# A change to a kernel

A Trainium2 kernel in raw Bass. Each change is traced through the code before it is run; then its result is given, and at the end why.

## The inputs

From the reference program:

~~~python
D_MODEL = 1024
BATCH = 1
SEQ = 256
DEPTH = 2
DEC_BATCH = 8
DEC_SEQ = 4
PAST_LEN = 256
PAGE_SIZE = 128
N_HEADS = 8
HEAD_DIM = D_MODEL // N_HEADS
IDX_HEADS = 8
IDX_DIM = 64
IDX_TOPK = 256
IDX_QBLOCK = 64
ATTN_SCALE = HEAD_DIM ** -0.5
ATTN_SPLITS = (N_HEADS * HEAD_DIM,
               2 * N_HEADS * HEAD_DIM,
               3 * N_HEADS * HEAD_DIM,
               3 * N_HEADS * HEAD_DIM + IDX_HEADS * IDX_DIM,
               3 * N_HEADS * HEAD_DIM + IDX_HEADS * IDX_DIM + IDX_DIM)
ATTN_IN = 3 * N_HEADS * HEAD_DIM + IDX_HEADS * IDX_DIM + IDX_DIM + IDX_HEADS
GM_CHUNK = 128
GM_WIDTH = D_MODEL
GM_GROUPS = 8
GM_GROUP_DIM = GM_WIDTH // GM_GROUPS
D_FF = 2816
N_EXPERTS = 8
TOP_K_EXPERTS = 2
D_FF_EXPERT = 3584
N_ATTN_LAYERS = (DEPTH + 1) // 2
N_GMLP_LAYERS = DEPTH // 2
EPS = 1e-6
NEG = -1e30
kernel_name = 'dsa_gmlp_hybrid_step'
~~~

The reference program's inputs, by name, type and shape:

~~~text
x_prompt: float32 [1, 256, 1024]
x_sample: float32 [8, 4, 1024]
cache_k: float32 [1, 20, 128, 8, 128]
cache_v: float32 [1, 20, 128, 8, 128]
cache_kidx: float32 [1, 20, 128, 64]
page_table: int32 [8, 2]
norm_mix: float32 [2, 1024]
norm_ffn: float32 [2, 1024]
attn_w_in: float32 [1, 1024, 3656]
attn_g_q: float32 [1, 128]
attn_g_k: float32 [1, 128]
attn_g_kidx: float32 [1, 64]
attn_w_out: float32 [1, 1024, 1024]
gm_w_in: float32 [1, 1024, 2048]
gm_ln_g: float32 [1, 1024]
gm_ln_b: float32 [1, 1024]
gm_w_s: float32 [1, 8, 128, 128]
gm_b_s: float32 [1, 8, 128]
gm_w_out: float32 [1, 1024, 1024]
ffn_w_gate: float32 [1, 1024, 2816]
ffn_w_up: float32 [1, 1024, 2816]
ffn_w_down: float32 [1, 2816, 1024]
moe_w_router: float32 [1, 1024, 8]
moe_w_gate: float32 [1, 8, 1024, 3584]
moe_w_up: float32 [1, 8, 1024, 3584]
moe_w_down: float32 [1, 8, 3584, 1024]
~~~

## The kernel

This version passes the check below. Parts that the changes do not touch are left out, as marked.

~~~python
import itertools
from contextlib import ExitStack
import concourse.bass as bass
from concourse import mybir
from concourse.alu_op_type import AluOpType as ALU
F32 = mybir.dt.float32
F32R = mybir.dt.float32r
I32 = mybir.dt.int32
ACT = mybir.ActivationFunctionType
AX = mybir.AxisListType
P = 128
D = 1024
KD = D // P
NP = 256
NSEQ, TS = 8, 4
NS = NSEQ * TS
T = NP + NS
ROWS = [P, P, NS]
H, HD = 8, 128
# ... lines 20 to 26 left out
E = 8
CH = 512
NCH = DFE // CH
# ... lines 30 to 39 left out
QU = 4
WRING = 4
NV = 5
WD = 3
# ... lines 44 to 55 left out
class Bank:
# ... lines 57 to 59 left out
    def add(self, name, consumer):
        self.index[name] = len(self.order)
        self.order.append(consumer)
    def ap(self, name):
        return self.banks[self.index[name] % len(self.banks)]
    def full(self, name):
        return self.full_sem, self.index[name] + 1
    def freed(self, name):
        n = self.index[name]
        who = self.order[n]
        return self.freed_sem[who], self.order[:n + 1].count(who)
    def free_sem(self, name):
        return self.freed_sem[self.order[self.index[name]]]
    def room(self, engine, name):
        n = self.index[name] - len(self.banks)
        if n >= 0:
            who = self.order[n]
            engine.wait_ge(self.freed_sem[who], self.order[:n + 1].count(who))
def build(nc, a, out):
    ctx = ExitStack()
    def sem(name):
        return ctx.enter_context(nc.semaphore(name))
    def sb(name, shape, dt=F32, stack=None):
        return (stack or ctx).enter_context(nc.sbuf_tensor(name, shape, dt))
    def both(name, shape, stack=None):
        with ExitStack() as under:
            bits12 = sb(name + "_r", shape, F32R, stack=under)
        return sb(name, shape, stack=stack), bits12
# ... lines 88 to 95 left out
    assert IH * T + NSEQ * NS + T + 2 * WS + 2 * NS * IH <= SLOT
# ... lines 97 to 99 left out
    ones = sb("ones", [P, P])
    upper = sb("upper", [P, P])
    iota = sb("iota", [P, P])
    epst = sb("epst", [P, 1])
    trunk = ExitStack()
    xT = sb("xT", [P, KD, T], stack=trunk)
    hT, hT_r = both("hT", [P, KD, T], trunk)
    bmask = sb("bmask", [NS, NSEQ], stack=trunk)
# ... lines 108 to 113 stand in the diff
    under.close()
    tok = sb("tok", [P, 3, D], stack=early)
    vmask3 = sb("vmask3", [NS, TS, NSEQ], stack=early)
    vmask = sb("vmask", [NS, TS], stack=early)
    selm = sb("selm", [P, 2, NS], stack=early)
# ... lines 119 to 161 left out
    pt_i = sb("pt_i", [1, NSEQ * PAGES], I32, stack=early)
    pair_sel = sb("pair_sel", [P, H, 2 * TS], stack=early)
    kipT = sb("kipT", [P, NSEQ * PAGES, P], stack=early)
    kip = sb("kip", [P, NSEQ * PAGES, 2, ID], stack=early)
    early.close()
    dense = ExitStack()
    wd = sb("wd", [P, WD, 1024], F32R, stack=dense)
    hL, hL_r = both("hL", [P, KD, T], dense)
    ffn = ExitStack()
# ... lines 171 to 176 stand in the diff
    gu = sb("gu", [P, KD, T], stack=gm)
    lng = sb("lng", [P, D], stack=gm)
    lnb = sb("lnb", [P, D], stack=gm)
    wsr = sb("wsr", [P, 8, P], stack=gm)
    wsT = sb("wsT", [P, 8, P], stack=gm)
    wsS = sb("wsS", [NS, 8, NS], stack=gm)
    wst4 = sb("wst4", [NS, 8, TS], stack=gm)
    bsb = sb("bsb", [P, 8, P], stack=gm)
    bn = sb("bn", [P, 3, 12], stack=gm)
    mv = sb("mv", [P, 3, 4], stack=gm)
    gm.close()
    dense.close()
    trunk.close()
# ... lines 190 to 229 left out
    a_full, a_act, a_dve = sem("a_full"), sem("a_act"), sem("a_dve")
    b_full, b_act, b_dve = sem("b_full"), sem("b_act"), sem("b_dve")
    A = Bank(banks[0:6], a_full, {"act": a_act, "dve": a_dve})
    B = Bank(banks[6:8], b_full, {"act": b_act, "dve": b_dve})
    w_in = [sem(f"w_in{i}") for i in range(RING)]
    x_in = [sem(f"x_in{i}") for i in range(3)]
    par_in, pt_in, kip_in, gm_in, wr_in, ws_in = (sem(n) for n in
        ("par_in", "pt_in", "kip_in", "gm_in", "wr_in", "ws_in"))
    const, zeros, chain, achain, pchain = (sem(n) for n in ("const", "zeros", "chain", "achain", "pchain"))
    sq_act, sq_dve, root, h_ready = (sem(n) for n in ("sq_act", "sq_dve", "root", "h_ready"))
    par_ok, kisq_ok, kiroot, kiT_ok, kip2_ok, kieps_ok = (sem(n) for n in ("par_ok", "kisq_ok", "kiroot", "kiT_ok", "kip2_ok", "kieps_ok"))
    hg_ready = sem("hg_ready")
    score_ok, masked, smask_ok, selw_ok = (sem(n) for n in ("score_ok", "masked", "smask_ok", "selw_ok"))
    qsq, qroot, qk_ok = (sem(n) for n in ("qsq", "qroot", "qk_ok"))
    neg_ok, exp_ok, p_ok = (sem(n) for n in ("neg_ok", "exp_ok", "p_ok"))
    kt_free, part_used = sem("kt_free"), sem("part_used")
    v_head, v_tail, v_used, o_used = (sem(n) for n in ("v_head", "v_tail", "v_used", "o_used"))
    pair_ok, stat_zero, stat_head = (sem(n) for n in ("pair_ok", "stat_zero", "stat_head"))
    stored = sem("stored")
    ln_ok, lnroot, ws_ok, wsS_ok = (sem(n) for n in ("ln_ok", "lnroot", "ws_ok", "wsS_ok"))
    mk_ok, mix_ok, ln_bad = (sem(n) for n in ("mk_ok", "mix_ok", "ln_bad"))
    moe_zero, neg_m1, ex_ok, sel_ok, items_ok = (sem(n) for n in ("moe_zero", "neg_m1", "ex_ok", "sel_ok", "items_ok"))
# ... lines 252 to 257 stand in the diff
    ro_full, xgr_ok = sem("ro_full"), sem("xgr_ok")
    heTh_ok, xgh_ok, hoh_ok, yh_ok = (sem(n) for n in ("heTh_ok", "xgh_ok", "hoh_ok", "yh_ok"))
    sg_ok, he_ok, heT_ok, xg_ok, pickT_ok, y_ok, pick_ok, sc_ok = (sem(n) for n in
        ("sg_ok", "he_ok", "heT_ok", "xg_ok", "pickT_ok", "y_ok", "pick_ok", "sc_ok"))
    SCORES = {3 + g: g for g in range(6)}
# ... lines 263 to 268 left out
    B.add(("ssq", 0), "act")
# ... lines 270 to 290 left out
    for half in range(2):
# ... lines 292 to 294 left out
        for half in range(2):
# ... lines 296 to 318 left out
    for i in range(NSEQ // 2):
        A.add(("ov", i, 0), "act")
        A.add(("ov", i, 1), "dve")
    B.add("so", "act")
    for m in range(KD):
# ... lines 324 to 330 stand in the diff
    B.add(("ssq", 2), "act")
    for half in range(2):
        for m in range(3):
            A.add(("gv", m, half), "act")
# ... lines 335 to 341 stand in the diff
        A.add(("mix", g), "dve")
    for m in range(KD):
        A.add(("go", m), "dve")
        if m == 4:
            for t in range(3):
                A.add(("xo", t, 0), "act")
    B.add("rtT", "dve")
    B.add("rt", "dve")
# ... lines 350 to 352 left out
        for half in range(2):
# ... lines 354 to 374 left out
        last = min(4 * i + 3, NFB - 1)
        stream += [(("fg", i), A.full(("fg", last))), (("fu", i), A.full(("fu", last)))]
    for half in range(2):
# ... lines 378 to 385 left out
    for n, (name, _) in enumerate(stream):
# ... lines 387 to 393 left out
    for half in range(2):
        quarters += [(("v", half), "rows", q) for q in range(QU)]
    F0 = len(quarters)
    for f in range(NFB):
        quarters += [(("fg", f // 4), "cols", f % 4), (("fu", f // 4), "cols", f % 4)]
    for half in range(2):
        for part in range(3):
            quarters += [(("fd", half, part), "rows", q) for q in range(min(8, NFB - 8 * part) // 2)]
    for half in range(2):
# ... lines 403 to 405 left out
    first_of = {}
    for n, (tile, _, _) in enumerate(quarters):
        first_of.setdefault(tile, n)
    VQ0 = first_of["v", 0]
    FD0, GV0, GU0, GO0 = (first_of[t] for t in (("fd", 0, 0), ("gv", 0), ("gu", 0), ("go", 0)))
# ... lines 411 to 414 left out
        width = min(CH, DFF - CH * tile[1]) if tile[0] in ("fg", "fu") else CH
# ... lines 416 to 425 left out
    def of_pair(g, pg, e, part, bank=None):
# ... lines 427 to 478 left out
    def _(sp):
# ... lines 480 to 483 left out
        for n, (name, _) in enumerate(stream):
# ... lines 485 to 520 left out
            elif name[0] == "fd":
                _, half, part = name
# ... lines 523 to 531 left out
        def expert_tile(e, g, kind, c):
# ... lines 533 to 537 left out
            else:
                chunks = a["moe_w_down"][0].rearrange("e (c f) d -> (e c) f d", c=NCH)
# ... lines 540 to 559 left out
    def _(pool):
        done = [0]
        def link(ins):
            done[0] += 1
            ins.then_inc(pchain, 1)
            pool.wait_ge(pchain, done[0])
# ... lines 566 to 624 left out
        last = nc.gpsimd.memset(htok[2 * NS:P, 4, :].bitcast(F32), 0.0)
        last.then_inc(moe_zero, 1)
    @block.scalar
    def _(act):
        nonlocal N_STORED
        done = [0]
        def link(ins):
            done[0] += 1
            ins.then_inc(achain, 1)
            act.wait_ge(achain, done[0])
        def copy(dst, src):
            return nc.scalar.activation(dst, src, ACT.Copy)
        def store(dst, src):
            nonlocal N_STORED
            N_STORED += 1
            act.dma_start(dst, src).then_inc(stored, 16)
        split = [0]
        def heads_before(stop):
            while split[0] < stop:
                n = split[0]
                act.wait_ge(*arrived_at[quarters[n][0]])
                ahead, first = (WRING, 0) if n < F0 else (WD, F0)
                if n >= first + ahead:
                    act.wait_ge(d_used, n - ahead + 1)
                copy(its_heads(n), in_tile(n)).then_inc(d_head, 1)
                split[0] += 1
        def h_heads(ready, seen, src=hL):
            for c in range(KD):
                act.wait_ge(ready, seen + c + 1)
                copy(hT_r[:, c, :], src[:, c, :]).then_inc(h_head, 1)
        start_counters(act, pickT_ok)
        act.dma_start(xin[:, 0, :], x_prompt[0:P, :]).then_inc(x_in[0], 16)
        for r, w in enumerate((a["norm_mix"][0], a["norm_ffn"][0], a["norm_mix"][1], a["norm_ffn"][1])):
            act.dma_start(small[8 * r:8 * r + 8, :], w.rearrange("(c p) -> c p", p=P)).then_inc(par_in, 16)
        act.dma_start(small[32:33, :], a["attn_g_q"]).then_inc(par_in, 16)
# ... lines 660 to 671 stand in the diff
        nc.scalar.activation(hT[:, 4:8, :], xT[:, 4:8, :], ACT.Square).then_inc(sq_act, 1)
        act.wait_ge(zeros, 1)
        def take_qi(p):
            act.wait_ge(*A.full(("qi", p)))
            bank = A.ap(("qi", p))
# ... lines 677 to 680 left out
            last.then_inc(a_act, 1)
        take_qi(0)
        act.wait_ge(*B.full(("ssq", 0)))
        nc.scalar.activation(rt[:], B.ap(("ssq", 0))[:, 0:T], ACT.Sqrt, bias=epst[:, 0:1], scale=1.0 / D)\
          .then_inc(b_act, 1)
        take_qi(2)
        act.wait_ge(sq_dve, 1)
# ... lines 688 to 690 left out
        nc.scalar.activation(kisq[:], A.ap("ki")[:, 0:T], ACT.Square).then_inc(kisq_ok, 1)
        act.wait_ge(*B.full("kissq"))
        nc.scalar.activation(rt[:], B.ap("kissq")[:, 0:T], ACT.Sqrt, scale=1.0 / P).then_inc(b_act, 1)
        heads_before(3)
        for q in range(4):
            act.wait_ge(*A.full(("kipt", q)))
            copy(kipT[:, 4 * q:4 * q + 4, :], A.ap(("kipt", q))[:].rearrange("p (a s) -> p a s", a=4)).then_inc(a_act, 1)
        def take_indexer(n):
            if n == 0:
# ... lines 700 to 702 left out
                copy(kitok[0:NS, 2, :], kio[0:NS, 2, 0:ID]).then_inc(a_act, 1)
                for g in range(2):
                    act.wait_ge(*A.full(("iss", g)))
                    nc.scalar.activation(rls[:, g, :], A.ap(("iss", g))[:, 0:WS], ACT.Relu, scale=ID ** -0.5)\
                      .then_inc(a_act, 1)
            elif n in SCORES:
                g = SCORES[n]
                act.wait_ge(h_tail, KD)
                act.wait_ge(*A.full(("is", g)))
                nc.scalar.activation(rl[:, g, :], A.ap(("is", g))[:], ACT.Relu, scale=ID ** -0.5).then_inc(a_act, 1)
        for n in range(17):
            if n < 16:
# ... lines 715 to 717 left out
                nc.scalar.activation(sq2[:, n % 2, :], A.ap(("qk", n))[:, 0:T], ACT.Square).then_inc(qsq, 1)
                heads_before(n + 1 + WRING)
            if n >= 1:
# ... lines 721 to 724 left out
                nc.scalar.activation(rt2[:, j % 2, :], B.ap(("qkn", j))[:, 0:T], ACT.Sqrt, bias=epst[:, 0:1],
                                     scale=1.0 / HD).then_inc(b_act, 1)
# ... lines 727 to 733 left out
        for half in range(2):
# ... lines 735 to 755 left out
        def take_kt(n):
# ... lines 757 to 759 left out
            copy(KT[:, n % 2, 0:4, :], A.ap(("ktr", n, 0))[:].rearrange("p (h s) -> p h s", h=4)).then_inc(a_act, 1)
# ... lines 761 to 765 left out
        def take_pair(i):
# ... lines 767 to 769 left out
            copy(so_sb[:, i % 2, 0:CH], A.ap(("ov", i, 0))[:]).then_inc(a_act, 1)
        take_kt(0)
        value_head(0)
        for b in range(NSEQ):
# ... lines 774 to 776 left out
            if 1 <= b <= NU:
# ... lines 778 to 781 left out
                copy(PT[:, u % 2, :], A.ap(("pt", u))[:]).then_inc(a_act, 1)
            if 2 * b + 2 < NPG:
                take_kt(2 * b + 2)
            if 2 <= b <= NU + 1:
# ... lines 786 to 789 left out
                copy(hT[:, hs[0]:hs[0] + nh, P * i:P * i + P],
                     A.ap(("o", u))[:, 0:nh * P].rearrange("p (h t) -> p h t", h=nh)).then_inc(a_act, 1)
        act.wait_ge(*B.full("st"))
        act.wait_ge(stored, 16 * N_STORED)
        copy(stS, B.ap("st")[:]).then_inc(b_act, 1)
        act.wait_ge(*B.full("stn"))
        copy(stN, B.ap("stn")[0:NS, 0:H * NS]).then_inc(b_act, 1)
# ... lines 797 to 809 left out
        for n in range(3, NPG):
            value_head(n)
            if n % 4 == 3 and n > 4:
                take_pair(n // 4 - 1)
        take_pair(NSEQ // 2 - 1)
# ... lines 815 to 837 stand in the diff
        act.dma_start(lng[:], a["gm_ln_g"][0:1, :].broadcast_to([P, D])).then_inc(gm_in, 16)
# ... lines 839 to 864 stand in the diff
        def half_squares(m, half):
            r = ROWS[m]
            out = xtok[0:r, m, CH:D] if half == 0 else squares[0:r, m, :]
            nc.scalar.activation(out, A.ap(("xo", m, half))[0:r, :], ACT.Square,
                                 accum_out=ss[0:r, half, m:m + 1]).then_inc(ss_ok, 1)
        def take_xtok(m, half):
            r = ROWS[m]
            copy(xtok[0:r, m, CH * half:CH * half + CH], A.ap(("xo", m, half))[0:r, :]).then_inc(a_act, 1)
        nc.scalar.activation(rtok[0:1, 3:4], epst[0:1, 0:1], ACT.Sqrt)
        act.wait_ge(ss_zero, 1)
        for m in range(KD):
            heads_before(min(GO0 + m + 1 + WD, GO0 + KD))
            act.wait_ge(*A.freed(("go", m)))
            nc.scalar.activation(uT[:, m, :], xT[:, m, :], ACT.Copy, scale=gT[:, 24 + m:25 + m]).then_inc(uT_ok, 1)
# ... lines 879 to 887 left out
        nc.scalar.activation(rtok[:, 0:3], ss[:, 0, 0:3], ACT.Sqrt, bias=epst[:, 0:1], scale=1.0 / D).then_inc(rroot, 1)
# ... lines 889 to 892 left out
        for m in range(3):
            for half in range(2):
                act.wait_ge(*A.full(("ho", m, half)))
                r = ROWS[m]
                nc.scalar.activation(token_rows(m, 0)[:, CH * half:CH * half + CH], A.ap(("ho", m, half))[0:r, :], ACT.Copy,
                                     scale=rtok[0:r, m:m + 1]).then_inc(hoh_ok, 1)
# ... lines 899 to 910 left out
        def silu(i, c):
            nc.scalar.activation(he[:], banks[c % NCH % 2][:], ACT.Silu).then_inc(sg_ok, 1)
# ... lines 913 to 915 left out
        act.wait_ge(*B.full("rt"))
# ... lines 917 to 919 left out
        for half in range(2):
            take_rows(half + 1, banks[6 + half], half)
        for half in range(2):
            act.wait_ge(ga_full, half + 1)
            take_gathered(banks[6 + half], half)
        for m in range(3):
            act.wait_ge(neg_m1, m + 1)
            nc.scalar.activation(ex[0:ROWS[m], m, :], lg[0:ROWS[m], m, 0:E], ACT.Exp,
                                 bias=cden[0:ROWS[m], m, 0:1]).then_inc(ex_ok, 1)
# ... lines 929 to 972 left out
    def _(dve):
        v = nc.vector
        done = [0]
        def link(ins):
            done[0] += 1
            ins.then_inc(chain, 1)
            dve.wait_ge(chain, done[0])
        split, turned = [VQ0], [KD]
        def tails_before(stop):
            while split[0] < stop:
                n = split[0]
                dve.wait_ge(d_head, n + 1)
                v.tensor_tensor(in_tile(n, ring_r), in_tile(n), its_heads(n).bitcast(F32), ALU.subtract)\
                 .then_inc(d_tail, 1)
                split[0] += 1
        def h_tail_of(c):
# ... lines 989 to 1008 stand in the diff
        for c in range(KD):
            dve.wait_ge(*A.full(("xt", c)))
            if c == 0:
                dve.wait_ge(*A.freed("par"))
            v.tensor_scalar(hE[:, c, :], A.ap(("xt", c))[:, 0:T], gT[:, c:c + 1], None, ALU.mult).then_inc(hg_ready, 1)
            v.tensor_copy(xT[:, c, :], A.ap(("xt", c))[:, 0:T]).then_inc(a_dve, 1)
# ... lines 1015 to 1017 left out
        link(v.tensor_scalar(madd_t[:], vmask[:], 1.0, -NEG, ALU.subtract, ALU.mult))
        dve.wait_ge(sq_act, 1)
        link(v.tensor_tensor(hT[:, 0:4, :], hT[:, 0:4, :], hT[:, 4:8, :], ALU.add))
        link(v.tensor_tensor(hT[:, 0:2, :], hT[:, 0:2, :], hT[:, 2:4, :], ALU.add))
        v.tensor_tensor(hT[:, 0, :], hT[:, 0, :], hT[:, 1, :], ALU.add).then_inc(sq_dve, 1)
        dve.wait_ge(zeros, 1)
        def take_qi(p):
# ... lines 1025 to 1030 left out
            last.then_inc(a_dve, 1)
        take_qi(1)
        dve.wait_ge(*B.freed(("ssq", 0)))
# ... lines 1034 to 1037 left out
        for c in range(KD):
            v.tensor_tensor(hN[:, c, :], hE[:, c, :], rt[:], ALU.mult).then_inc(h_ready, 1)
# ... lines 1040 to 1042 left out
        v.scalar_tensor_tensor(out=kiT[:], in0=A.ap("ki")[:, 0:T], scalar=gT[:, 34:35], in1=rt[:],
                               op0=ALU.mult, op1=ALU.mult).then_inc(a_dve, 1)
        dve.wait_ge(*A.full("wi"))
        v.tensor_scalar(wi[:], A.ap("wi")[:, 0:2 * IH].rearrange("p (m h) -> p m h", m=2), IH ** -0.5, None, ALU.mult)
        v.tensor_scalar(wiT[:], A.ap("wi")[0:IH, 64:64 + NS], IH ** -0.5, None, ALU.mult).then_inc(a_dve, 1)
        dve.wait_ge(*A.freed("wi"))
        for c in range(KD):
            dve.wait_ge(h_head, c + 1)
            v.tensor_tensor(hE_r[:, c, :], hN[:, c, :], hT_r[:, c, :].bitcast(F32), ALU.subtract).then_inc(h_tail, 1)
        dve.wait_ge(*A.full("wrep"))
        v.tensor_tensor(selw[:, 0, :], selm[:, 0, :], A.ap("wrep")[:, 0:NS], ALU.mult)
        v.tensor_tensor(selw[:, 1, :], selm[:, 1, :], A.ap("wrep")[:, 0:NS], ALU.mult).then_inc(a_dve, 1)
        def take_sample_scores():
            dve.wait_ge(*A.full("isel"))
            v.tensor_copy(scs[:], A.ap("isel")[0:NS, 0:WS]).then_inc(a_dve, 1)
# ... lines 1058 to 1107 left out
        for n in range(16):
            dve.wait_ge(*B.freed(("qkn", n)))
            link(v.reciprocal(rt2[:, n % 2, :], rt2[:, n % 2, :]))
            dst, g = (qT, 32) if n < 8 else (kT, 33)
# ... lines 1112 to 1123 left out
        for _ in choosing:
# ... lines 1125 to 1142 left out
        def take_kt(n):
# ... lines 1144 to 1146 left out
            v.tensor_copy(KT[:, n % 2, 4:8, :], A.ap(("ktr", n, 1))[:].rearrange("p (h s) -> p h s", h=4))\
             .then_inc(a_dve, 1)
# ... lines 1149 to 1152 left out
        def take_pair(i):
# ... lines 1154 to 1156 left out
            v.tensor_copy(so_sb[:, i % 2, CH:D], A.ap(("ov", i, 1))[:]).then_inc(a_dve, 1)
# ... lines 1158 to 1172 left out
        v.tensor_copy(maddr[:], A.ap("mrep")[:, 0:PAST + NS]).then_inc(a_dve, 1)
# ... lines 1174 to 1184 left out
        for g in range(2):
            dve.wait_ge(stat_head, g + 1)
            for pg in range(PAGES):
                for e in range(2):
                    last = v.tensor_tensor(of_pair(g, pg, e, 1), of_pair(g, pg, e, 0, A.ap(("spt", g))),
                                           of_pair(g, pg, e, 0).bitcast(F32), ALU.subtract)
            last.then_inc(a_dve, 1)
# ... lines 1192 to 1195 left out
        take_pair(NSEQ // 2 - 1)
        def residual(name, m):
            dve.wait_ge(*A.full((name, m)))
            v.tensor_tensor(xT[:, m, :], xT[:, m, :], A.ap((name, m))[:, 0:T], ALU.add).then_inc(a_dve, 1)
        dve.wait_ge(stored, 16 * 9)
# ... lines 1201 to 1232 stand in the diff
                v.bn_stats(bn[0:r, m, 6 * half:6 * half + 6], gv[0:r, m, CH * half:CH * half + CH]).then_inc(ln_bad, 1)
# ... lines 1234 to 1259 stand in the diff
            v.tensor_tensor(hL[:, g, 0:NP].rearrange("p (c i) -> p c i", c=2),
                            bank[:, 0:NP].rearrange("p (c i) -> p c i", c=2),
                            bsb[:, g, :].unsqueeze(1).broadcast_to([P, 2, P]), ALU.add)
            v.tensor_tensor(hL[:, g, NP:T].rearrange("p (b i) -> p b i", i=TS),
# ... lines 1264 to 1270 stand in the diff
        h_tail_of(KD - 1)
        for m in range(KD):
            tails_before(GO0 + min(m + 1 + WD, KD))
            residual("go", m)
        dve.wait_ge(*B.full("rtT"))
        v.tensor_copy(lgT[:], B.ap("rtT")[0:E, 0:T]).then_inc(b_dve, 1)
# ... lines 1277 to 1279 left out
        v.reciprocal(rtok[:, 0:3], rtok[:, 0:3]).then_inc(rroot, 1)
        dve.wait_ge(rroot, 2)
        dve.wait_ge(moe_zero, 1)
        dve.wait_ge(*B.full("rt"))
        for m in range(3):
            r = ROWS[m]
            last = v.tensor_scalar(lg[0:r, m, 0:E], B.ap("rt")[0:r, E * m:E * m + E], rtok[0:r, m:m + 1], None, ALU.mult)
        last.then_inc(b_dve, 1)
        dve.wait_ge(*B.freed("rt"))
        for m in range(3):
            r = ROWS[m]
            link(v.max(r8[0:r, m, :], lg[0:r, m, 0:E]))
            v.tensor_scalar(cden[0:r, m, 0:1], r8[0:r, m, 0:1], -1.0, None, ALU.mult).then_inc(neg_m1, 1)
# ... lines 1293 to 1299 left out
        for m in range(3):
            for half in range(2):
                r, part = ROWS[m], slice(CH * half, CH * half + CH)
                dve.wait_ge(hoh_ok, 2 * m + half + 1)
                v.scalar_tensor_tensor(out=token_rows(m, 1)[:, part], in0=A.ap(("ho", m, half))[0:r, :],
                                       scalar=rtok[0:r, m:m + 1], in1=token_rows(m, 0)[:, part].bitcast(F32),
                                       op0=ALU.mult, op1=ALU.subtract).then_inc(a_dve, 1)
# ... lines 1307 to 1320 left out
        v.tensor_copy(pos[0:NS, 2, :], A.ap("pos")[0:NS, 2 * E:3 * E]).then_inc(a_dve, 1)
# ... lines 1322 to 1355 left out
        def hidden(i, c):
            dve.wait_ge(sg_ok, i * NCH + (c + 1))
            v.tensor_tensor(he[:], he[:], banks[2 + c % NCH % 2][:], ALU.mult).then_inc(he_ok, 1)
# ... lines 1359 to 1362 left out
        for half in range(2):
# ... lines 1364 to 1404 left out
            add_back(last_item + 1, k, banks[END_BANK[k]])
    @block.tensor
    def _(pe):
        mm = nc.tensor.matmul
# ... lines 1409 to 1420 stand in the diff
            for c in range(k):
                if ready is not None:
                    pe.wait_ge(ready[0], ready[1] + c)
                last = mm(A.ap(group)[0:width, 0:ncols], tile[:, c, col:col + width], rhs[:, c, 0:ncols],
                          start=(c == 0), stop=(c == k - 1))
            last.then_inc(a_full, 1)
        def three(out, w_h, w_l, x_h, x_l, start, stop, weights_stay=True):
            def product(w, x, **flags):
                return mm(out, w, x, **flags) if weights_stay else mm(out, x, w, **flags)
# ... lines 1430 to 1443 stand in the diff
        def to_tokens(group, src, m, half, ready):
            A.room(pe, group)
            pe.wait_ge(*ready)
            r = ROWS[m]
            for j in range(4):
                last = tr(A.ap(group)[0:r, P * j:P * j + P], src[:, 4 * half + j, P * m:P * m + r], ident[:])
            last.then_inc(a_full, 1)
        def project_tokens_split(name, half, n0, tails, seen=None):
            for m in range(3):
                A.room(pe, (name, m, half))
            for q in range(QU):
                pe.wait_ge(*its_tails_ready(n0 + q))
                if seen is not None:
                    pe.wait_ge(h_tail, seen + 2 * q + 2)
                w_h, w_l = its_heads(n0 + q), in_tile(n0 + q, ring_r)
                for m in range(3):
                    tokens = slice(P * m, P * m + ROWS[m])
                    for j in range(2):
                        c = 2 * q + j
                        read, last = three(A.ap((name, m, half))[0:ROWS[m], :], w_h[:, j, :], w_l[:, j, :],
# ... lines 1464 to 1467 left out
                read.then_inc(d_used, 1)
# ... lines 1469 to 1481 left out
        for p in range(4):
            project(("qi", p), w3("qi"), P * p, (hg_ready, 1) if p == 0 else None, hE)
            if p == 1:
                B.room(pe, ("ssq", 0))
                pe.wait_ge(sq_dve, 1)
                mm(B.ap(("ssq", 0))[:, 0:T], ones[:], hT[:, 0, :], start=True, stop=True).then_inc(b_full, 1)
# ... lines 1488 to 1564 left out
        for half in range(2):
# ... lines 1566 to 1629 left out
        mm(A.ap("mrep")[:, 0:PAST + NS], rep32[:], madd_s[:], start=True, stop=True).then_inc(a_full, 1)
# ... lines 1631 to 1646 left out
        def values_of_pair(i):
# ... lines 1648 to 1650 left out
            for n in range(4 * i, 4 * i + 4):
                pe.wait_ge(v_tail, n + 1)
                left = stat[:, n % 2, n // 2, :]
                for half in range(2):
                    part = slice(CH * half, CH * half + CH)
                    read = mm(outs[half], left, value_heads(n)[:, part], start=(n == 4 * i), stop=False)
                read.then_inc(v_used, 1)
# ... lines 1658 to 1662 left out
        def heads_of_pair(i):
# ... lines 1664 to 1669 left out
            last.then_inc(b_full if i == NSEQ // 2 - 1 else o_used, 1)
        values_of_pair(0)
        for h in range(H):
            mm(so[:, NS * h:NS * h + NS], tok[0:NS, 2, P * h:P * h + P], own[:, NS * h:NS * h + NS],
               start=(h == 0), stop=False, skip_group_check=True)
        pe.wait_ge(pair_ok, 1)
        for i in range(1, NSEQ // 2):
            values_of_pair(i)
            heads_of_pair(i - 1)
        heads_of_pair(NSEQ // 2 - 1)
        for m in range(KD):
            weights(("wo", m // 4))
            if m == 0:
# ... lines 1683 to 1696 stand in the diff
                    w_h, w_l = its_heads(n), in_tile(n, ring_r)
                    for j in range(2):
                        f = 8 * part + 2 * q + j
# ... lines 1700 to 1705 stand in the diff
                            if f == NFB - 1:
                                last.then_inc(a_full, 1)
                    read.then_inc(d_used, 1)
# ... lines 1709 to 1717 stand in the diff
            for j in range(4):
                last = tr(A.ap(("wst", q))[:, P * j:P * j + P], wsr[:, 4 * q + j, :], ident[:])
            last.then_inc(a_full, 1)
        for c in range(KD):
            project_split(("gu", c), GU0 + c, hL_r)
            if c == 1:
                A.room(pe, "wsr")
                pe.wait_ge(ws_ok, 1)
                mm(A.ap("wsr")[0:NS, 0:8 * TS], rep4[:], wsT[0:TS, :, 0:TS], start=True, stop=True).then_inc(a_full, 1)
        pe.wait_ge(ln_ok, 4)
        pe.wait_ge(wsS_ok, 1)
# ... lines 1729 to 1791 left out
        def half_tile(i, n, kind, c):
            h = n % 2
            pe.wait_ge(q_tail, i * HI + (U0 + n + 1))
            w_h, w_l = hi_buf(n), lo_buf(n)
# ... lines 1796 to 1821 left out
        for half in range(2):
            gather_rows(half, banks[6 + half])
        for half in range(2):
# ... lines 1825 to 1894 left out
def kernel(**inputs):
# ... lines 1896 to 1905 left out
    for name, shape in OUTS.items():
        outs[name] = nc.dram_tensor(f"out_{name}", shape, F32, kind="ExternalOutput").ap()
# ... lines 1908 to 1911 left out
~~~

## The check

Each version is built for the chip and then run in the instruction-level simulator with its race detector on. The run must end, and the outputs must be finite and agree with the reference within bounds. A version can fail by a data race, a semaphore race, a deadlock, NaN or inf, wrong values, a read of memory that it has not written, or a refusal by the build. The simulator fills memory that was never written with NaN and refuses most reads of bytes that still belong to an earlier tile.

## Change 1, to the kernel above

~~~diff
--- before.py
+++ after.py
@@ -108,6 +108,7 @@
     rep4 = sb("rep4", [TS, NS], stack=trunk)
     gT = sb("gT", [P, 35], stack=trunk)
     rt = sb("rt", [P, T], stack=trunk)
+    rk = sb("rk", [P, 4], stack=trunk)
     early = ExitStack()
     under = ExitStack()
     hE, hE_r = both("hE", [P, KD, T], under)
@@ -171,6 +172,8 @@
     hh = sb("hh", [P, NFB, T], F32R, stack=ffn)
     hhl, hhl_r = both("hhl", [P, NFB, T], ffn)
     sg = sb("sg", [P, 2, T], stack=ffn)
+    hU = sb("hU", [P, KD, T], F32R, stack=ffn)
+    usq = sg
     ffn.close()
     gm = ExitStack()
     gv = sb("gv", [P, 3, D], stack=gm)
@@ -252,6 +255,8 @@
     d_head, d_tail, p_tail, d_used = (sem(n) for n in ("d_head", "d_tail", "p_tail", "d_used"))
     h_head, h_tail, hh_head, hh_tail = (sem(n) for n in ("h_head", "h_tail", "hh_head", "hh_tail"))
     q_head, q_tail, q_used = sem("q_head"), sem("q_tail"), sem("q_used")
+    usq_ok, usum_ok, r_ok, rk_ok, silu_ok, prod_ok, gelu_ok = (sem(n) for n in
+        ("usq_ok", "usum_ok", "r_ok", "rk_ok", "silu_ok", "prod_ok", "gelu_ok"))
     ss_zero, ss_ok, ssum_ok, rroot, uT_ok, wrg_ok = (sem(n) for n in
         ("ss_zero", "ss_ok", "ssum_ok", "rroot", "uT_ok", "wrg_ok"))
     t_full, pg_full, ga_full, sc_full = (sem(n) for n in ("t_full", "pg_full", "ga_full", "sc_full"))
@@ -324,7 +329,7 @@
         A.add(("wo", m), "dve")
     B.add(("ssq", 1), "act")
     for f in range(NFB):
-        A.add(("fg", f), "act")
+        A.add(("fg", f), "dve")
         A.add(("fu", f), "dve")
     for m in range(KD):
         A.add(("fd", m), "dve")
@@ -335,7 +340,7 @@
     for q in range(2):
         A.add(("wst", q), "act")
     for c in range(KD):
-        A.add(("gu", c), "act")
+        A.add(("gu", c), "dve")
         if c == 1:
             A.add("wsr", "dve")
     for g in range(8):
@@ -660,12 +665,15 @@
         act.dma_start(small[33:34, :], a["attn_g_k"]).then_inc(par_in, 16)
         act.dma_start(small[34:35, 0:ID], a["attn_g_kidx"]).then_inc(par_in, 16)
         act.dma_start(small[34:35, ID:P], a["attn_g_kidx"]).then_inc(par_in, 16)
-        def squares_and_root(n, xt_ready):
-            act.wait_ge(*xt_ready)
-            nc.scalar.activation(hT[:, 0:4, :], xT[:, 0:4, :], ACT.Square).then_inc(sq_act, 1)
-            act.wait_ge(*B.full(("ssq", n)))
-            nc.scalar.activation(rt[:], B.ap(("ssq", n))[:, 0:T], ACT.Sqrt, bias=epst[:, 0:1], scale=1.0 / D)\
-              .then_inc(b_act, 1)
+        def raw_heads(n, name, chunks, dst):
+            for m in chunks:
+                act.wait_ge(*A.freed((name, m)))
+                nc.scalar.activation(dst[:, m, :], xT[:, m, :], ACT.Copy, scale=gT[:, 8 * n + m:8 * n + m + 1])\
+                  .then_inc(h_head, 1)
+                k = KD * (n - 1) + m
+                if k >= 2:
+                    act.wait_ge(usum_ok, k - 1)
+                nc.scalar.activation(usq[:, m % 2, :], xT[:, m, :], ACT.Square).then_inc(usq_ok, 1)
         act.wait_ge(*A.freed(("xt", 3)))
         nc.scalar.activation(hT[:, 0:4, :], xT[:, 0:4, :], ACT.Square)
         act.wait_ge(*A.freed(("xt", KD - 1)))
@@ -815,23 +823,30 @@
         act.wait_ge(*B.full("so"))
         copy(hT[:, :, NP:T], B.ap("so")[:, 0:H * NS].rearrange("p (h q) -> p h q", h=H)).then_inc(b_act, 1)
         def hidden_head(f):
-            act.wait_ge(*A.freed(("fu", f)))
+            act.wait_ge(prod_ok, f + 1)
             copy(hh[:, f, :], hhl[:, f, :]).then_inc(hh_head, 1)
         act.wait_ge(stored, 16 * N_STORED)
         heads_before(F0 + WD)
-        squares_and_root(1, A.freed(("wo", KD - 1)))
-        h_heads(h_ready, KD)
+        raw_heads(1, "wo", range(KD), hU)
+        nc.scalar.activation(rk[0:1, 3:4], epst[0:1, 0:1], ACT.Sqrt)
         for f in range(NFB):
-            act.wait_ge(*A.full(("fg", f)))
-            if f >= 2:
-                act.wait_ge(*A.freed(("fu", f - 2)))
-            nc.scalar.activation(sg[:, f % 2, :], A.ap(("fg", f))[:, 0:T], ACT.Silu).then_inc(a_act, 1)
             heads_before(F0 + 2 * f + 1 + WD)
+            if f == 0:
+                act.wait_ge(*B.full(("ssq", 1)))
+                nc.scalar.activation(rt[:], B.ap(("ssq", 1))[:, 0:T], ACT.Sqrt, bias=epst[:, 0:1], scale=1.0 / D)\
+                  .then_inc(b_act, 1)
+            act.wait_ge(*A.freed(("fg", f)))
+            nc.scalar.activation(sg[:, f % 2, :], sg[:, f % 2, :], ACT.Silu).then_inc(silu_ok, 1)
             if f >= 1:
                 hidden_head(f - 1)
             heads_before(F0 + 2 * f + 2 + WD)
         hidden_head(NFB - 1)
+        heads_before(first_of["fd", 1, 0] + WD - 1)
+        raw_heads(2, "fd", range(4), hT_r)
+        heads_before(GV0 + WD - 1)
+        raw_heads(2, "fd", range(4, KD), hT_r)
         heads_before(GV0 + WD)
+        nc.scalar.activation(rk[0:1, 3:4], epst[0:1, 0:1], ACT.Sqrt)
         act.wait_ge(*A.freed(("fd", KD - 1)))
         act.dma_start(wr[:], a["moe_w_router"][0].rearrange("(k p) e -> p k e", p=P)).then_inc(wr_in, 16)
         act.dma_start(wsr[:], a["gm_w_s"][0].rearrange("g i j -> i g j")).then_inc(ws_in, 16)
@@ -839,26 +854,31 @@
         act.dma_start(lnb[:], a["gm_ln_b"][0:1, :].broadcast_to([P, D])).then_inc(gm_in, 16)
         act.dma_start(bsb[:].rearrange("p g i -> p (g i)"),
                       a["gm_b_s"].rearrange("o g i -> o (g i)").broadcast_to([P, 8 * P])).then_inc(gm_in, 16)
-        squares_and_root(2, A.freed(("fd", KD - 1)))
-        h_heads(h_ready, 2 * KD)
+        heads_before(GV0 + QU + WD - 1)
+        act.wait_ge(*B.full(("ssq", 2)))
+        sums = B.ap(("ssq", 2))
+        nc.scalar.activation(rk[:, 0:2], sums[:, T:T + 2 * E:E], ACT.Sqrt, bias=epst[:, 0:1], scale=1.0 / D)
+        nc.scalar.activation(rk[0:NS, 2:3], sums[0:NS, T + 2 * E:T + 2 * E + 1], ACT.Sqrt, bias=epst[0:NS, 0:1],
+                             scale=1.0 / D)
+        nc.scalar.activation(rt[:], sums[:, 0:T], ACT.Sqrt, bias=epst[:, 0:1], scale=1.0 / D).then_inc(b_act, 1)
         for half in range(2):
             heads_before(GV0 + QU * half + QU + WD)
             for m in range(3):
                 act.wait_ge(*A.full(("gv", m, half)))
+                act.wait_ge(rk_ok, 1)
                 r = ROWS[m]
-                nc.scalar.activation(gv[0:r, m, CH * half:CH * half + CH], A.ap(("gv", m, half))[0:r, :], ACT.Gelu)\
-                  .then_inc(a_act, 1)
+                nc.scalar.activation(gv[0:r, m, CH * half:CH * half + CH], A.ap(("gv", m, half))[0:r, :], ACT.Gelu,
+                                     scale=rk[0:r, m:m + 1]).then_inc(a_act, 1)
         for q in range(2):
             act.wait_ge(*A.full(("wst", q)))
             copy(wsT[:, 4 * q:4 * q + 4, :], A.ap(("wst", q))[:].rearrange("p (g i) -> p g i", g=4)).then_inc(a_act, 1)
+        act.wait_ge(ln_ok, 1)
+        nc.scalar.activation(mv[:, 0:2, 2:3], mv[:, 0:2, 1:2], ACT.Sqrt, bias=epst[:, 0:1])
+        nc.scalar.activation(mv[0:NS, 2, 2:3], mv[0:NS, 2, 1:2], ACT.Sqrt, bias=epst[0:NS, 0:1]).then_inc(lnroot, 1)
         for c in range(KD):
             heads_before(GU0 + c + 1 + WD)
-            act.wait_ge(*A.full(("gu", c)))
-            nc.scalar.activation(gu[:, c, :], A.ap(("gu", c))[:, 0:T], ACT.Gelu).then_inc(a_act, 1)
-            if c == 2:
-                act.wait_ge(ln_ok, 1)
-                nc.scalar.activation(mv[:, 0:2, 2:3], mv[:, 0:2, 1:2], ACT.Sqrt, bias=epst[:, 0:1])
-                nc.scalar.activation(mv[0:NS, 2, 2:3], mv[0:NS, 2, 1:2], ACT.Sqrt, bias=epst[0:NS, 0:1]).then_inc(lnroot, 1)
+            act.wait_ge(*A.freed(("gu", c)))
+            nc.scalar.activation(gu[:, c, :], gu[:, c, :], ACT.Gelu).then_inc(gelu_ok, 1)
         act.wait_ge(ln_ok, 4)
         store(o_gv, gv[0:NS, 2, :])
         h_heads(mix_ok, 0)
@@ -989,20 +1009,18 @@
             turned[0] += 1
             dve.wait_ge(h_head, turned[0])
             v.tensor_tensor(hL_r[:, c, :], hL[:, c, :], hT_r[:, c, :].bitcast(F32), ALU.subtract).then_inc(h_tail, 1)
-        def norm(n, xt_ready, dst=None):
-            if xt_ready:
-                dve.wait_ge(*xt_ready)
-            v.tensor_tensor(hT[:, 4:8, :], xT[:, 4:8, :], xT[:, 4:8, :], ALU.mult).then_inc(sq_dve, 1)
-            dve.wait_ge(*B.freed(("ssq", n)))
-            link(v.reciprocal(rt[:], rt[:]))
-            for c in range(KD):
-                v.scalar_tensor_tensor(out=(hT if dst is None else dst)[:, c, :], in0=xT[:, c, :],
-                                       scalar=gT[:, 8 * n + c:8 * n + c + 1],
-                                       in1=rt[:], op0=ALU.mult, op1=ALU.mult).then_inc(h_ready, 1)
-                if dst is hL and c >= 1:
-                    h_tail_of(c - 1)
-            if dst is hL:
-                h_tail_of(KD - 1)
+        def raw_tail(n, m, heads):
+            turned[0] += 1
+            dve.wait_ge(h_head, turned[0])
+            v.scalar_tensor_tensor(out=hL_r[:, m, :], in0=xT[:, m, :], scalar=gT[:, 8 * n + m:8 * n + m + 1],
+                                   in1=heads[:, m, :].bitcast(F32), op0=ALU.mult, op1=ALU.subtract).then_inc(h_tail, 1)
+            k = KD * (n - 1) + m
+            dve.wait_ge(usq_ok, k + 1)
+            if m == 0:
+                v.tensor_copy(rt[:], usq[:, 0, :]).then_inc(usum_ok, 1)
+            else:
+                dve.wait_ge(usum_ok, k)
+                v.tensor_tensor(rt[:], rt[:], usq[:, m % 2, :], ALU.add).then_inc(usum_ok, 1)
         start_counters(dve, sc_ok, y_ok, q_tail)
         dve.wait_ge(*A.full("par"))
         v.tensor_copy(gT[:], A.ap("par")[:, 0:35]).then_inc(a_dve, 1)
@@ -1201,32 +1219,51 @@
         tails_before(F0 + WD)
         for m in range(KD):
             residual("wo", m)
-        norm(1, A.freed(("wo", KD - 1)), hL)
+            if m:
+                raw_tail(1, m - 1, hU)
+        raw_tail(1, KD - 1, hU)
+        tails_before(F0 + 1 + WD)
+        dve.wait_ge(*B.freed(("ssq", 1)))
+        v.reciprocal(rt[:], rt[:]).then_inc(r_ok, 1)
+        dve.wait_ge(r_ok, 1)
         def hidden_tail(f):
             dve.wait_ge(hh_head, f + 1)
             v.tensor_tensor(hhl_r[:, f, :], hhl[:, f, :], hh[:, f, :].bitcast(F32), ALU.subtract)\
              .then_inc(hh_tail, 1)
         for f in range(NFB):
+            dve.wait_ge(*A.full(("fg", f)))
+            if f >= 2:
+                dve.wait_ge(prod_ok, f - 1)
+            v.tensor_tensor(sg[:, f % 2, :], A.ap(("fg", f))[:, 0:T], rt[:], ALU.mult).then_inc(a_dve, 1)
             tails_before(F0 + 2 * f + 1 + WD)
-            dve.wait_ge(*A.full(("fu", f)))
-            dve.wait_ge(*A.freed(("fg", f)))
-            v.tensor_tensor(hhl[:, f, :], sg[:, f % 2, :], A.ap(("fu", f))[:, 0:T], ALU.mult).then_inc(a_dve, 1)
             if f >= 1:
                 hidden_tail(f - 1)
+            dve.wait_ge(*A.full(("fu", f)))
+            v.tensor_tensor(hhl[:, f, :], A.ap(("fu", f))[:, 0:T], rt[:], ALU.mult).then_inc(a_dve, 1)
+            dve.wait_ge(*A.freed(("fu", f)))
+            dve.wait_ge(silu_ok, f + 1)
+            v.tensor_tensor(hhl[:, f, :], hhl[:, f, :], sg[:, f % 2, :], ALU.mult).then_inc(prod_ok, 1)
             tails_before(F0 + 2 * f + 2 + WD)
         hidden_tail(NFB - 1)
-        tails_before(first_of["fd", 1, 0] + WD)
-        for m in range(KD):
-            residual("fd", m)
-            if m == 3:
-                tails_before(GV0 + WD)
-        norm(2, A.freed(("fd", KD - 1)), hL)
+        tails_before(first_of["fd", 1, 0] + WD - 1)
+        for half in range(2):
+            for m in range(4 * half, 4 * half + 4):
+                residual("fd", m)
+                if m > 4 * half:
+                    raw_tail(2, m - 1, hT_r)
+            raw_tail(2, 4 * half + 3, hT_r)
+            if half == 0:
+                tails_before(GV0 + WD - 1)
+        tails_before(GV0 + QU + WD - 1)
+        dve.wait_ge(*B.freed(("ssq", 2)))
+        v.reciprocal(rk[:, 0:2], rk[:, 0:2])
+        v.reciprocal(rk[0:NS, 2:3], rk[0:NS, 2:3]).then_inc(rk_ok, 1)
+        v.reciprocal(rt[:], rt[:]).then_inc(r_ok, 1)
+        dve.wait_ge(r_ok, 2)
         dve.wait_ge(wr_in, 16)
         v.tensor_tensor(wrg[:], wr[:], gT[:, 24:32].unsqueeze(2).broadcast_to([P, KD, E]), ALU.mult).then_inc(wrg_ok, 1)
         tails_before(GU0 + WD)
         for m in range(3):
-            if m:
-                tails_before(GU0 + WD + m)
             r = ROWS[m]
             for half in range(2):
                 dve.wait_ge(*A.freed(("gv", m, half)))
@@ -1234,26 +1271,39 @@
             dve.wait_ge(ln_bad, 2 * m + 2)
             ins = v.bn_aggr(mv[0:r, m, 0:2], bn[0:r, m, :])
         ins.then_inc(ln_ok, 1)
-        dve.wait_ge(*A.full("wsr"))
-        v.tensor_copy(wst4[:], A.ap("wsr")[0:NS, 0:8 * TS].rearrange("p (g i) -> p g i", g=8)).then_inc(a_dve, 1)
-        dve.wait_ge(*A.freed("wsr"))
-        for g in range(8):
-            last = v.tensor_tensor(wsS[:, g, :].rearrange("p (b i) -> p b i", i=TS),
-                                   wst4[:, g, :].unsqueeze(1).broadcast_to([NS, NSEQ, TS]),
-                                   bmask[:].unsqueeze(2).broadcast_to([NS, NSEQ, TS]), ALU.mult)
-        last.then_inc(wsS_ok, 1)
-        dve.wait_ge(lnroot, 1)
-        link(v.reciprocal(mv[:, 0:2, 3:4], mv[:, 0:2, 2:3]))
-        link(v.reciprocal(mv[0:NS, 2, 3:4], mv[0:NS, 2, 2:3]))
-        dve.wait_ge(gm_in, 48)
-        for m in range(3):
-            r = ROWS[m]
-            link(v.tensor_scalar(gv[0:r, m, :], gv[0:r, m, :], mv[0:r, m, 0:1], mv[0:r, m, 3:4],
-                                 ALU.subtract, ALU.mult))
-            link(v.tensor_tensor(gv[0:r, m, :], gv[0:r, m, :], lng[0:r, :], ALU.mult))
-            v.tensor_tensor(gv[0:r, m, :], gv[0:r, m, :], lnb[0:r, :], ALU.add).then_inc(ln_ok, 1)
-            tails_before(GU0 + WD + 3 + m)
-        tails_before(GO0 + WD)
+        def row_norm():
+            dve.wait_ge(lnroot, 1)
+            link(v.reciprocal(mv[:, 0:2, 3:4], mv[:, 0:2, 2:3]))
+            link(v.reciprocal(mv[0:NS, 2, 3:4], mv[0:NS, 2, 2:3]))
+            dve.wait_ge(gm_in, 48)
+            for m in range(3):
+                r = ROWS[m]
+                link(v.tensor_scalar(gv[0:r, m, :], gv[0:r, m, :], mv[0:r, m, 0:1], mv[0:r, m, 3:4],
+                                     ALU.subtract, ALU.mult))
+                yield
+                link(v.tensor_tensor(gv[0:r, m, :], gv[0:r, m, :], lng[0:r, :], ALU.mult))
+                yield
+                v.tensor_tensor(gv[0:r, m, :], gv[0:r, m, :], lnb[0:r, :], ALU.add).then_inc(ln_ok, 1)
+                yield
+        norming = row_norm()
+        for c in range(KD):
+            dve.wait_ge(*A.full(("gu", c)))
+            v.tensor_tensor(gu[:, c, :], A.ap(("gu", c))[:, 0:T], rt[:], ALU.mult).then_inc(a_dve, 1)
+            tails_before(GU0 + c + 1 + WD)
+            if c == 1:
+                dve.wait_ge(*A.full("wsr"))
+                v.tensor_copy(wst4[:], A.ap("wsr")[0:NS, 0:8 * TS].rearrange("p (g i) -> p g i", g=8)).then_inc(a_dve, 1)
+                dve.wait_ge(*A.freed("wsr"))
+                for g in range(8):
+                    last = v.tensor_tensor(wsS[:, g, :].rearrange("p (b i) -> p b i", i=TS),
+                                           wst4[:, g, :].unsqueeze(1).broadcast_to([NS, NSEQ, TS]),
+                                           bmask[:].unsqueeze(2).broadcast_to([NS, NSEQ, TS]), ALU.mult)
+                last.then_inc(wsS_ok, 1)
+            else:
+                for _ in range(1 if c == 0 else 2):
+                    next(norming, None)
+        for _ in norming:
+            pass
         for g in range(8):
             dve.wait_ge(*A.full(("mix", g)))
             bank = A.ap(("mix", g))
@@ -1264,7 +1314,7 @@
                             bank[:, NP:T].rearrange("p (b i) -> p b i", i=TS),
                             bsb[:, g, 0:TS].unsqueeze(1).broadcast_to([P, NSEQ, TS]), ALU.add).then_inc(a_dve, 1)
             dve.wait_ge(*A.freed(("mix", g)))
-            dve.wait_ge(*A.freed(("gu", g)))
+            dve.wait_ge(gelu_ok, g + 1)
             v.tensor_tensor(hL[:, g, :], hL[:, g, :], gu[:, g, :], ALU.mult).then_inc(mix_ok, 1)
             if g:
                 h_tail_of(g - 1)
@@ -1409,12 +1459,16 @@
         tr = nc.tensor.transpose
         def weights(name):
             pe.wait_ge(*arrived_at[name])
-        def ssq(n):
+        def sum_of_squares(n):
+            bank = B.ap(("ssq", n))
             B.room(pe, ("ssq", n))
-            pe.wait_ge(sq_act, n + 1)
-            pe.wait_ge(sq_dve, n + 1)
-            for c in range(KD):
-                last = mm(B.ap(("ssq", n))[:, 0:T], ones[:], hT[:, c, :], start=(c == 0), stop=(c == KD - 1))
+            pe.wait_ge(usum_ok, KD * n)
+            last = mm(bank[:, 0:T], ones[:], rt[:], start=True, stop=True)
+            if n == 2:
+                for m in range(3):
+                    r = ROWS[m]
+                    last = mm(bank[0:r, T + E * m:T + E * m + E], rt[:, P * m:P * m + r], ones[:, 0:E],
+                              start=True, stop=True)
             last.then_inc(b_full, 1)
         def project(group, tile, col, ready, rhs=hT, k=KD, width=P, ncols=T):
             A.room(pe, group)
@@ -1430,14 +1484,14 @@
             product(w_h, x_h, start=start, stop=False)
             read = product(w_h, x_l, start=False, stop=False)
             return read, product(w_l, x_h, start=False, stop=stop)
-        def project_split(group, n, tails, ready=None):
+        def project_split(group, n, tails, ready=None, heads=hT_r):
             A.room(pe, group)
             pe.wait_ge(*its_tails_ready(n))
             w_h, w_l = its_heads(n), in_tile(n, ring_r)
             for c in range(KD):
                 if ready is not None:
                     pe.wait_ge(h_tail, ready + c)
-                read, last = three(A.ap(group)[:, 0:T], w_h[:, c, :], w_l[:, c, :], hT_r[:, c, :],
+                read, last = three(A.ap(group)[:, 0:T], w_h[:, c, :], w_l[:, c, :], heads[:, c, :],
                                    tails[:, c, :], c == 0, c == KD - 1)
             read.then_inc(d_used, 1)
             last.then_inc(a_full, 1)
@@ -1683,14 +1737,13 @@
                 pe.wait_ge(*A.freed(("o", NU - 1)))
                 pe.wait_ge(*B.freed("so"))
             project(("wo", m), w3(("wo", m // 4)), P * (m % 4), None)
-        ssq(1)
         for f in range(NFB):
-            project_split(("fg", f), F0 + 2 * f, hL_r, KD + 1 if f == 0 else None)
-            project_split(("fu", f), F0 + 2 * f + 1, hL_r)
+            project_split(("fg", f), F0 + 2 * f, hL_r, KD + 1 if f == 0 else None, hU)
+            if f == 0:
+                sum_of_squares(1)
+            project_split(("fu", f), F0 + 2 * f + 1, hL_r, None, hU)
         n = FD0
         for half in range(2):
-            for m in range(4):
-                A.room(pe, ("fd", 4 * half + m))
             for part in range(3):
                 for q in range(min(8, NFB - 8 * part) // 2):
                     pe.wait_ge(*its_tails_ready(n))
@@ -1700,6 +1753,8 @@
                         if half == 0:
                             pe.wait_ge(hh_tail, f + 1)
                         for m in range(4):
+                            if f == 0:
+                                A.room(pe, ("fd", 4 * half + m))
                             cols_ = slice(P * m, P * m + P)
                             read, last = three(A.ap(("fd", 4 * half + m))[:, 0:T], w_h[:, j, cols_], w_l[:, j, cols_],
                                                hh[:, f, :], hhl_r[:, f, :], f == 0, f == NFB - 1)
@@ -1709,9 +1764,10 @@
                     n += 1
                 if part < 2:
                     last.then_inc(part_used, 1)
-        ssq(2)
         for half in range(2):
             project_tokens_split("gv", half, GV0 + QU * half, hL_r, 2 * KD if half == 0 else None)
+            if half == 0:
+                sum_of_squares(2)
         pe.wait_ge(ws_in, 16)
         for q in range(2):
             A.room(pe, ("wst", q))
~~~

### Trace

1. The diff in order:
- New `rk` [P,4] in `trunk`.
- New `hU` [P,8,288] F32R in `ffn`, and `usq = sg`.
- Seven new semaphores.
- `fg` and `gu` change consumer from act to dve.
- `squares_and_root` is replaced by `raw_heads`.
- The act FFN loop, the fd heads, `rk` and the gelus are rewritten.
- `norm` is replaced by `raw_tail`, with the sum kept in `rt`.
- The DVE FFN, fd, layer-norm and gu code is reordered, and `row_norm` is a generator.
- The mix reads wait on `gelu_ok`.
- `ssq` becomes `sum_of_squares`, `project_split` takes heads, and the fd `room` calls move inward.

2. Overlays. From the start of `ffn`, `hh` covers 0..25344, `hhl` 25344..50688, `sg` 50688..52992 and `hU` 52992..62208. In `gm`, `gv` ends at 12288, `gu` 21504, `lng` 25600, `lnb` 29696, `wsr` 33792, `wsT` 37888, `wsS` 38912, `wst4` 39040, `bsb` 43136, and `bn` and `mv` below 43400. Can the DMAs issued after `A.freed(("fd", KD - 1))` hit `usq` while `raw_tail(2, 7)` reads it? Those into gm tiles cannot: `sg` begins at 50688, above every gm tile. Those DMAs do cover `hhl`, but fd 7 is full by then, so PE has read it.

3. `hU` over `early` bytes. It is first written after `act.wait_ge(stored, 16 * N_STORED)` and after DVE frees wo 0. PE's wo matmuls read `hT` and the weight ring, and the attention matmuls precede them on PE. Printed early readers are therefore finished. The other early tiles and the ring's placement are left out. `rk` adds little; the space total cannot be formed.

4. `raw_heads(1)` and `raw_tail(1)`. `h_head` is 8 on entry and `turned` is 8, so m=0 waits for 9. `h_tail` reaches 9, matching PE's `KD + 1`. Is `xT[:, m]` safe on DVE? The head waited on `A.freed(("wo", m))`, so the residual has completed before the tail. Keeping the heads in `hU` leaves `hT` intact for the remaining wo matmuls.

5. The `usq` slots. Square k waits `usum_ok >= k-1`: k=2 needs 1, so slot 0's sum has been taken; k=7 needs 6. DVE at m waits `usq_ok >= k+1` and `usum_ok >= k`, which covers the read after write on `rt`, the hazard for which the Trainium skill says the Vector DRAIN is not enough. For n=2, k=8 reuses slot 0 after `hidden_head(21)` waited `prod_ok >= 22`; k=15 needs 14. Progress: act at m needs sums through m-2, which DVE took after residual m-1. No cycle.

6. `rt`. PE waits `usum_ok >= 8`, act overwrites after B full, DVE inverts after B freed and waits `r_ok`. At n=2, `tensor_copy` overwrites `rt` after `hh_head` 22, which follows the last product and so the last reader. PE waits for 16. Ordered.

7. Bank counts. a_dve must follow add order: DVE frees fg f, fu f, then fd, then gu0, gu1, wsr, gu2. It does. Act frees gv then wst. Nothing on act still increments for fg or gu.

8. FFN handshakes. At f, DVE waits `prod_ok >= f-1` before rewriting `sg[f % 2]`, so product f-2 has read it. Silu waits fg freed; the product waits `A.freed(("fu", f))` and `silu_ok >= f+1`. Head f-1 waits `prod_ok >= f`. Is there a cycle at f=0? Act's `heads_before(F0 + 1 + WD)` needs `d_used` of fg 0, whose weights and tails exist already. PE then runs the sum, act the root, DVE the reciprocal and fg 0; PE fu 0 needs none of these. At f=10, act needs quarter F0+20 used, which is fg 10. At f=21, `hidden_tail(20)` waits for a head act produces after silu 21, which needs only fg 21 freed. It moves.

9. fd. Rooms: fd 0 reuses fg 19's bank, fd 3 fu 20's, fd 4 fg 21's, fd 5 fu 21's, fd 6 fd 0's, fd 7 fd 1's. Half 1 may wait inside f=0 for fd 0 freed, which needs only fd 0 full. Before residual fd 0, tails exist through FD1+1, past all half 0 needs. `heads_before(GV0 + WD - 1)` needs all but the last fd quarter used, and its heads come before residual 4. `hT_r` and `hL_r` are overwritten when wo and fu are long done.

10. gv and the second sum. PE runs gv half 0, then the sum, then half 1's rooms. Act's `heads_before(GV0 + QU + WD - 1)` needs three gv quarters used, available. The extra outputs lie at columns 288..311 of a 512-column bank. By the Trainium skill's PSUM page, a `first_mm` clears bits and not data, so completed groups in one bank keep their values. `sums[:, T:T + 2 * E:E]` picks 288 and 296, and the sample column is 304. `rk` rows 32..127 of column 2 are neither written nor read. The gelus wait `rk_ok`. Half 1's rooms need half 0's gelus, which need only this finished sum.

11. Layer norm and gu. Act waits `ln_ok` 1 before its gu loop; DVE reaches that from gv alone, and act's heads through GU0+2 precede it. `tails_before(GU0 + c + 1 + WD)` matches act's own call, whose last quarter needs gu c used. The generator gets 1 + 12 steps for nine yields, in time for `ln_ok` 4. wsr is produced after gu 1, where DVE takes it; the increment of `ws_ok` is left out. `wsS_ok` comes at c=1. The last c gives GO0+WD, replacing the removed call.

12. Mix. `gelu_ok >= g+1` guards `gu`, and act's gelus do not depend on mix. Act then rewrites `hT_r` after mix full, later on PE than all gu matmuls. `h_ready` loses its later increments; the printed waits on it go too.

13. Arithmetic. The norm factor commutes with each projection, is applied before Silu and Gelu and to the up branch, and sits per token in `rk`. Operands are legal: one PSUM input per Vector instruction, a [P,1] scale on ScalarE.

14. The riskiest new access is DVE and act sharing `sg` as `usq` and as gate, closed by `usum_ok`, `prod_ok` and `hidden_head`'s wait. `hU` over left-out early tiles is the remaining exposure. The forecast is that the version passes.

Verdict before the run: it passes the check (chance of passing: 80 in 100).

### Result

The version passed the check. It also gave the right result on a Trainium2 chip.

## Why change 1 passed

A near version deadlocked:

~~~text
DeadlockException: Deadlock detected!
simulate(): machine quiescent with 53 timeline(s) still parked — deadlock:
  core 0 I-1282: parked on SemWait { wait: SyncWait { sync_type: semaphore, id: 157, ant_name: Some("stored"), wait_mode: sem_ge_imm, wait_value: Some(160), wait_reg: None }, receive_overhead_ns: 8 }
  core 0 I-2154: parked on SemWait { wait: SyncWait { sync_type: semaphore, id: 158, ant_name: Some("ln_ok"), wait_mode: sem_ge_imm, wait_value: Some(1), wait_reg: None }, receive_overhead_ns: 8 }
[cut]
~~~

From that version to this one:

~~~diff
--- before.py
+++ after.py
@@ -1265,6 +1265,4 @@
         tails_before(GU0 + WD)
         for m in range(3):
-            if m:
-                tails_before(GU0 + WD + m)
             r = ROWS[m]
             for half in range(2):
~~~

The easiest place to break was the cycle of the Scalar and Vector engines around the layer norm. The change puts `act.wait_ge(ln_ok, 1)` ahead of the whole gu loop. Up to there Scalar has made heads only as far as `heads_before(GV0 + QU * half + QU + WD)`, which at half 1 is GU0 + WD. The next ones come from `heads_before(GU0 + c + 1 + WD)`, after that wait.

Vector raises `ln_ok` to 1 by `ins.then_inc(ln_ok, 1)`, after its statistics loop. The near version kept `tails_before(GU0 + WD + m)` inside that loop. At m = 1 this needs `d_head` at GU0 + WD + 1, one head more than Scalar has made, so each engine waits for the other. The message shows I-2154 parked on `ln_ok` 1, which fits Scalar. Vector's matching `d_head` park is likely among the cut lines. The `stored` 160 park is likely a consequence.

Here Vector asks for no more than `tails_before(GU0 + WD)` before `ln_ok` 1, and the later tails come in its gu loop. In the kernel before the change the same inner tails were safe, because Scalar waited for `ln_ok` only at `if c == 2:`, after heads up to GU0 + 3 + WD. The rule comes from the code: a queue that stops at a wait issues nothing behind it.

The trace in hindsight. Step 11 decided it: "act's heads through GU0+2 precede it" is the exact margin, since WD is 3 and the last head has index GU0 + 2. It did not note that the removed inner calls would have exceeded that margin. One step has a false reason: step 10 says that half 1's rooms need half 0's gelus. Bank set A has six banks, and the three half 0 groups stand between fd and half 1, so the rooms of `("gv", m, 1)` wait for fd 5, 6 and 7 to be freed. The residuals do that earlier, so the conclusion stands. Steps 3 and 11 left two things to lines not printed: the early tiles and ring under `hU`, and the increment of `ws_ok`. The pass settles both for the simulator, and the correct result on the chip shows no harm there. The space total in step 3 is settled by the build.

To carry over. When a wait is moved ahead of a loop that also produces for another engine, count what had been produced by that point. Then compare it with everything the other engine asks for before it raises the awaited semaphore.
